# A change to a kernel

A Trainium2 kernel in raw Bass. Each change is traced through the code before it is run; then its result is given, and at the end why.

## The inputs

From the reference program:

~~~python
D_MODEL = 1024
BATCH = 1
SEQ = 128
DEPTH = 1
DEC_BATCH = 1
DEC_SEQ = 1024
PAST_LEN = 128
GRID_W = 64
ML_HEADS = 4
ML_DK = 128
ML_DV = 128
ML_WIDTH = ML_HEADS * ML_DV
HG_HEADS = 4
HG_DK = 128
HG_DV = 128
HG_WIDTH = HG_HEADS * HG_DV
AT_HEADS = 8
AT_KV_HEADS = 2
AT_GROUP = AT_HEADS // AT_KV_HEADS
AT_HD = 64
AT_WIDTH = AT_HEADS * AT_HD
N_BRANCH = 3
BRANCH_W = ML_WIDTH
FFN_HIDDEN = -(-8 * D_MODEL // (3 * 256)) * 256
CHUNK = 64
Q_BLOCK = 128
ROPE_THETA = 10000.0
EPS = 1e-6
IN_SIZES = (ML_HEADS * ML_DK, ML_HEADS * ML_DK, ML_WIDTH, ML_WIDTH, 2 * 2 * ML_HEADS,
            HG_HEADS * HG_DK, 2 * HG_HEADS * HG_DK, HG_WIDTH, HG_WIDTH,
            AT_HEADS * AT_HD, AT_KV_HEADS * AT_HD, AT_KV_HEADS * AT_HD, N_BRANCH * D_MODEL)
IN_COLS = 2 * ML_HEADS * ML_DK + 2 * ML_WIDTH + 4 * ML_HEADS + 3 * HG_HEADS * HG_DK + 2 * HG_WIDTH + (AT_HEADS + 2 * AT_KV_HEADS) * AT_HD + N_BRANCH * D_MODEL
~~~

The reference program's inputs, by name, type and shape:

~~~text
x_prompt: float32 [1, 128, 1024]
x_sample: float32 [1, 1024, 1024]
c: float32 [1, 1024]
cache_k: float32 [1, 1, 128, 2, 64]
cache_v: float32 [1, 1, 128, 2, 64]
state_ml_C: float32 [1, 1, 2, 4, 128, 128]
state_ml_n: float32 [1, 1, 2, 4, 128]
state_ml_m: float32 [1, 1, 2, 4]
state_hg_S: float32 [1, 1, 2, 4, 128, 128]
c_ctx: float32 [1024]
w_ada: float32 [1, 1024, 6144]
b_ada: float32 [1, 6144]
norm1_g: float32 [1, 1024]
norm2_g: float32 [1, 1024]
w_in: float32 [1, 1024, 8464]
ml_gate_b: float32 [1, 2, 2, 4]
ml_norm_g: float32 [1, 512]
hg_lb_logits: float32 [1, 2, 512]
hg_norm_g: float32 [1, 512]
q_norm_g: float32 [1, 64]
k_norm_g: float32 [1, 64]
w_branch: float32 [1, 3, 512, 1024]
w_out: float32 [1, 1024, 1024]
w_ffn_in: float32 [1, 1024, 5632]
w_ffn_out: float32 [1, 2816, 1024]
final_g: float32 [1024]
~~~

## The kernel

This version passes the check below. Parts that the changes do not touch are left out, as marked.

~~~python
from contextlib import ExitStack
import concourse.bass as bass
import numpy as np
from concourse import mybir
F32 = mybir.dt.float32
F32R = mybir.dt.float32r
I32 = mybir.dt.int32
BF16 = mybir.dt.bfloat16
ALU = mybir.AluOpType
ACT = mybir.ActivationFunctionType
AX = mybir.AxisListType
P = 128
D = 1024
KD = D // P
CTX, LAT = 128, 1024
T = CTX + LAT
NT = T // P
TH = T // 3
# ... lines 19 to 24 left out
FFN = 2816
NH = FFN // P
EPS = 1e-6
HALF = 256
UNIT = KD * HALF
NTB = 5
# ... lines 31 to 33 left out
GR = 32 + 4
# ... lines 35 to 37 left out
def three_passes(pe, out, lhs, rhs, first, last):
    for n, (a, b) in enumerate(HL):
        mm = pe.matmul(out, lhs[a], rhs[b], start=first and n == 0, stop=last and n == 2)
    return mm
class Core:
    pass
class Phase:
    def __init__(self, nc, tag):
        self.nc, self.tag, self.stack, self.sems = nc, tag, ExitStack(), []
    def __enter__(self):
        return self
    def __exit__(self, *a):
        self.stack.__exit__(*a)
        self.nc.clear_and_free_semaphores(self.sems)
        self.nc.all_engine_barrier()
    def sb(self, name, shape, dt=F32):
        return self.stack.enter_context(self.nc.sbuf_tensor(f"{self.tag}_{name}", shape, dt))
    def sem(self, name):
        handle = self.nc.alloc_semaphore(f"{self.tag}_{name}")
        self.sems.append(handle)
        return handle
    def block(self):
        return self.stack.enter_context(self.nc.Block())
class Chain:
    def __init__(self, eng, sem):
        self.eng, self.sem, self.n = eng, sem, 0
# ... lines 64 to 79 left out
        mm = pe.matmul(g.ps[r, bank, :], g.sc[:, k, :], w[:, k, :], start=k < 4, stop=k >= KD - 4)
# ... lines 81 to 83 left out
        mm = pe.matmul(cols[:, 8 * b + 2 * t:8 * b + 2 * t + 2], row[:, t * P:t * P + P], g.sel[:], start=True, stop=True)
# ... lines 85 to 87 left out
    bias = g.vcol[:, b0:b0 + 16].unsqueeze(2).broadcast_to([P, 16, 2])
# ... lines 89 to 93 left out
def front(nc, g):
    io, ps = g.io, g.ps
    WL = 2 * P
    WK = WL + 16
    NR = 2
    GROUPS = ((0, 1), (1, 4), (5, 4))
    with Phase(nc, "prj") as ph:
        with nc.sbuf_tensor("prj_xt", [P, NT, D], F32) as xt:
# ... lines 102 to 107 left out
        raw = [ph.sb(f"raw{i}", [P, UNIT]) for i in range(NR)]
        w = [[ph.sb(f"w{n}{i}", [P, KD * 512], F32R) for i in range(2)] for n in ("hi", "lo")]
        stage = ph.sb("tst", [P, 6 * 512])
        tst = [stage[:, 512 * i:512 * i + 512] for i in range(6)]
        junk = stage[:, 1024:2048]
# ... lines 113 to 115 left out
        ss, ms, rstd, half = (ph.sb(n, [P, NT]) for n in ("ss", "ms", "rstd", "half"))
        grow = ph.sb("grow", [98, 512])
        bias, m0 = ph.sb("bias", [GR, 2]), ph.sb("m0", [GR, 1])
# ... lines 119 to 122 left out
        rows_in, pool, squared, rstd_done = ph.sem("rows_in"), ph.sem("pool"), ph.sem("squared"), ph.sem("rstd_done")
        x_in = [ph.sem(f"x_in{i}") for i in range(4)]
# ... lines 125 to 134 left out
        dve, gin, cleared, kept, mg_done = (ph.sem(n) for n in ("dve", "gin", "cleared", "kept", "mg_done"))
# ... lines 136 to 162 left out
        block = ph.block()
        @block.sync
        def _(sp):
            def load(u, src, width):
                if u >= NR:
                    if kinds[u - NR] == "w":
                        sp.wait_ge(lo_done, w_count(u - NR))
                    else:
                        sp.wait_ge(ada_used, a_count(u - NR))
                sp.dma_start(raw[u % NR][:, 0:width], src).then_inc(raw_in[u % NR], 16)
# ... lines 173 to 229 left out
        def _(gp):
            gp.memset(g.ident[:], 0.0).then_inc(pool, 1)
            gp.memset(half[:], -0.5).then_inc(pool, 1)
            gp.wait_ge(pool, 1)
            gp.affine_select(out=g.ident[:], in_=g.ident[:], compare_op=ALU.not_equal, fill=1.0,
                             base=0, pattern=[[-1, P]], channel_multiplier=1).then_inc(ident_done, 1)
            gp.memset(g.sc[:], 0.0).then_inc(sc_clear, 1)
            gp.memset(mg[:], 0.0).then_inc(cleared, 1)
            for n, (t0, nt) in enumerate(GROUPS):
                gp.wait_ge(squared, t0 + nt)
                gp.tensor_scalar(ms[:, t0:t0 + nt], ss[:, t0:t0 + nt], 1.0 / D, EPS, ALU.mult, ALU.add).then_inc(pool, 1)
                gp.wait_ge(pool, 3 + n)
                gp.tensor_tensor(rstd[:, t0:t0 + nt], ms[:, t0:t0 + nt], half[:, t0:t0 + nt], ALU.pow).then_inc(rstd_done, 1)
            gp.wait_ge(turned, 24)
            gp.memset(keep[:], 1.0).then_inc(kept, 1)
            gp.wait_ge(kept, 1)
            gp.memset(keep[0:HEADS, 0:T:P], 0.0).then_inc(kept, 1)
            gp.memset(keep[32:GR, P - 1:T:P], 0.0).then_inc(kept, 1)
# ... lines 248 to 369 left out
            def square(i):
                if i:
                    act.wait_ge(squared, i)
                act.activation(junk, xt[:, i, :], ACT.Square, accum_out=ss[:, i:i + 1]).then_inc(squared, 1)
# ... lines 374 to 571 left out
        self.g, self.first, self.count, self.banks = g, first, count, banks
        self.raw = [ph.sb(f"graw{i}", [P, KD, P]) for i in range(2)]
        self.w = [[ph.sb(f"gw{n}{i}", [P, KD, P], F32R) for i in range(2)] for n in ("hi", "lo")]
# ... lines 575 to 577 left out
        self.hi, self.lo, self.mm, self.ev = (ph.sem(n) for n in ("ghi", "glo", "gmm", "gev"))
        self.at = {"PE": 0, "ACT": 0, "DVE": 0, "SP": 0}
    def _next(self, who, n, most):
        lo = self.at[who]
        self.at[who] = min(lo + n, most)
        return range(lo, self.at[who])
    def load(self, sp, n):
        for j in self._next("SP", n, self.count):
            if j >= 2:
                sp.wait_ge(self.lo, j - 1)
            src = self.g.io["w_bg"][self.first + j].rearrange("p (k n) -> p k n", k=KD)
            sp.dma_start(self.raw[j % 2][:], src).then_inc(self.raw_in[j % 2], 16)
# ... lines 590 to 633 left out
def mlstm(nc, g):
    io, ps = g.io, g.ps
    V1 = DK + 1
    SC, TR, CA, CB, YT, CT = range(6)
    OUT = (4, 0, 4)
    with Phase(nc, "mls") as ph:
# ... lines 640 to 655 left out
        ss, ms, rstd, half = (ph.sb(n, [P, NT]) for n in ("ss", "ms", "rstd", "half"))
# ... lines 657 to 659 left out
        sem = {n: ph.sem(n) for n in ("const", "r6", "wsl", "mol", "mask", "misc", "cols", "dx", "wsx", "qw", "smm", "pw",
                                      "kt", "kw", "cmm", "st", "omm", "dve", "y", "sq", "ss", "ms", "rstd", "yn", "ytm",
                                      "yte", "yout", "cout")}
        gates = Gates(g, ph, 0, 12, (6, 7))
        groups = range(3)
        block = ph.block()
# ... lines 666 to 725 left out
                gp.wait_ge(sem["ms"], h + 1)
                gp.tensor_tensor(rstd[:], ms[:], half[:], ALU.pow).then_inc(sem["rstd"], 1)
# ... lines 728 to 733 left out
                    pe.wait_ge(sem["pw"], 6 * h + 2 * n)
# ... lines 735 to 753 left out
            def out(h, n):
                s = h % 2
                if n == 2:
                    pe.wait_ge(sem["y"], 3 * h + 1)
                for d in range(2):
                    for j in range(3):
                        t = 3 * n + j
                        c = slice(t * P, t * P + P)
                        to = ps[:, OUT[n] + d, j * V1:j * V1 + V1]
                        mm = pe.matmul(to, ub[s][:, d, c], va[s][:, t, :], start=True, stop=t == 0)
                        if t:
                            mm = pe.matmul(to, wsb[:, d, c], st[:, d, t, :], start=False, stop=True)
                    mm.then_inc(sem["omm"], 1)
# ... lines 767 to 787 left out
                pe.wait_ge(sem["pw"], 6 * h + 6)
# ... lines 789 to 839 left out
                        act.wait_ge(sem["ss"], 3 * h + n)
# ... lines 841 to 843 left out
                act.wait_ge(sem["ss"], 3 * h + 3)
                act.activation(ms[:], ss[:], ACT.Copy, bias=EPS, scale=1.0 / DK).then_inc(sem["ms"], 1)
# ... lines 846 to 866 left out
        def _(v):
            link = Chain(v, sem["dve"])
            QS = DK ** -0.5
# ... lines 870 to 877 left out
                                               op0=ALU.mult, op1=ALU.mult).then_inc(sem["pw"], 1)
# ... lines 879 to 934 left out
                        v.wait_ge(sem["ms"], h)
                    v.tensor_reduce(ss[:, three], sq[:], AX.X, ALU.add).then_inc(sem["ss"], 1)
                gates.split(v, 2)
                v.wait_ge(sem["rstd"], h + 1)
# ... lines 939 to 947 left out
def hgrn(nc, g):
    io, ps = g.io, g.ps
    LEVELS = 8
    OUT = (4, 5, 6)
    with Phase(nc, "hgr") as ph:
# ... lines 953 to 964 left out
        ss, ms, rstd, half = (ph.sb(n, [P, NT]) for n in ("ss", "ms", "rstd", "half"))
# ... lines 966 to 968 left out
        sem = {n: ph.sem(n) for n in ("const", "mask", "hfl", "gates", "ini", "lmm", "pc", "upd", "far", "diag", "ktm", "kte",
                                      "smm", "dve", "omm", "sq", "ss", "ms", "rstd", "yn", "ytm", "yte", "yout", "cout", "st")}
        gates = Gates(g, ph, 12, 12, (7,))
        block = ph.block()
# ... lines 973 to 978 left out
            def load(h):
                s = h % 2
                if h >= 2:
                    sp.wait_ge(sem["yout"], 16 * (h - 1))
                tok = lambda c: g.tok_dram[:, h * P + c:h * P + c + P].rearrange("(t p) v -> p t v", p=P)
                for dst, src in ((q[s][:], g.feat_dram[(h + R_HQ) * P:(h + R_HQ) * P + P, :]),
                                 (va[s][:], tok(C_HI)), (hg[s][:], tok(C_HG)),
                                 (s0[s][:, 0, :], io["hg_s0"][0, h * P:h * P + P, :]),
                                 (s0[s][:, 1, :], io["hg_s0"][1, h * P:h * P + P, :]),
                                 (gn[s][:], io["hg_g"][h * P:h * P + P, :])):
                    sp.dma_start(dst, src).then_inc(loaded[s], 16)
# ... lines 990 to 1009 left out
        def _(gp):
            gp.memset(half[:], -0.5).then_inc(sem["const"], 1)
            gp.memset(ad[:], 0.0).then_inc(sem["const"], 1)
            gp.memset(am[:], 0.0).then_inc(sem["const"], 1)
            for h in range(HEADS):
                gp.wait_ge(sem["st"], 6 * h + 6)
                for d in range(2):
                    gp.dma_start(g.outs["hg_s"][d, h * P:h * P + P, :], st[:, d, 0, :]).then_inc(sem["cout"], 16)
                for n in range(3):
                    three = slice(3 * n, 3 * n + 3)
                    gp.wait_ge(sem["ms"], 3 * h + n + 1)
                    gp.tensor_tensor(rstd[:, three], ms[:, three], half[:, three], ALU.pow).then_inc(sem["rstd"], 1)
            gp.wait_ge(sem["cout"], 32 * HEADS)
# ... lines 1023 to 1133 left out
        def _(act):
# ... lines 1135 to 1140 left out
            def work(h):
# ... lines 1142 to 1166 left out
                for n in range(3):
                    for d in range(2):
                        m = 2 * n + d
                        first = 3 * n if d == 0 else 6 - 3 * n
# ... lines 1171 to 1178 left out
                    act.wait_ge(sem["ss"], 3 * h + n + 1)
                    act.activation(ms[:, 3 * n:3 * n + 3], ss[:, 3 * n:3 * n + 3], ACT.Copy, bias=EPS, scale=1.0 / DK
                                   ).then_inc(sem["ms"], 1)
# ... lines 1182 to 1199 left out
        def _(v):
# ... lines 1201 to 1209 left out
            def work(h):
# ... lines 1211 to 1240 left out
                for n in range(3):
                    for d in range(2):
                        m = 2 * n + d
                        first = 3 * n if d == 0 else 6 - 3 * n
# ... lines 1245 to 1271 left out
                        v.wait_ge(sem["ms"], 3 * h - 2 + n)
                    v.tensor_reduce(ss[:, three], sq[:], AX.X, ALU.add).then_inc(sem["ss"], 1)
# ... lines 1274 to 1279 left out
                    v.wait_ge(sem["rstd"], 3 * h + n + 1)
# ... lines 1281 to 1292 left out
def attention(nc, g):
    io, ps = g.io, g.ps
# ... lines 1295 to 1298 left out
    QS = HD ** -0.5
    with Phase(nc, "att") as ph:
# ... lines 1301 to 1304 left out
        kt = [ph.sb(f"kt{n}", [P, KV, NK * P], F32R) for n in ("hi", "lo")]
# ... lines 1306 to 1330 left out
        sem = {n: ph.sem(n) for n in names.split()}
        block = ph.block()
# ... lines 1333 to 1336 left out
        def _(sp):
            tok = lambda c, w: g.tok_dram[:, c:c + w].rearrange("(t p) v -> p t v", p=P)
            with nc.allow_non_contiguous_dma(reason="rows of 64 values"):
                sp.dma_start(kn[:].rearrange("p t h d -> p t (h d)"), tok(C_AK, KV * HD)).then_inc(sem["load"], 16)
# ... lines 1341 to 1364 left out
        def _(gp):
# ... lines 1366 to 1399 left out
        def _(pe):
# ... lines 1401 to 1471 left out
            def group(i, kv, more):
# ... lines 1473 to 1511 left out
        def _(act):
# ... lines 1513 to 1528 left out
            for c in range(AH):
                act.activation(prc[:, c * P:c * P + P], ps[:, 4 + c // G, c % G * P:c % G * P + P], ACT.Exp,
                               bias=mxc[:, c:c + 1], scale=QS).then_inc(sem["cex"], 1)
# ... lines 1532 to 1547 left out
            def group(i, kv, more):
                n = 2 * i + kv
                if more:
                    queries(use(i, 0 if kv == 0 else 3), 1 - kv)
                for j in range(NT):
                    act.wait_ge(sem["s2"], 9 * n + j + 1)
                    act.wait_ge(sem["pv"], 9 * n + j + 1)
                    act.activation(pt[j % 3][:], ps[:, ST + j % 3, :], ACT.Exp, scale=QS).then_inc(sem["ex"], 1)
                    if j == 3 and kv == 0:
                        output(use(i, 1), i)
                if more:
                    shifts(use(i, 2 if kv == 0 else 4), 1 - kv)
# ... lines 1560 to 1569 left out
        def _(v):
# ... lines 1571 to 1573 left out
            v.wait_ge(sem["load"], 64)
# ... lines 1575 to 1692 left out
def blend(nc, g):
    io, ps = g.io, g.ps
    KB, NB = 4, 3
    with Phase(nc, "mrg") as ph:
        ys = [g.ys0[:], g.zb[:, 0:8 * T].rearrange("p (k t) -> p k t", t=T)]
        raw = [g.wraw[:, 2048 * s:2048 * s + 2048] for s in range(2)]
# ... lines 1699 to 1706 left out
        free = g.merged[:].rearrange("p k t -> p (k t)")
        xin, x1, xs, hm = ([free[:, (2 * n + i) * D:(2 * n + i + 1) * D] for i in range(2)] for n in range(4))
        hm = [x.rearrange("p (k n) -> p k n", k=KD) for x in hm]
        junk = free[:, 8 * D:9 * D]
        ss, ms, rstd = (ph.sb(n, [P, NT]) for n in ("ss", "ms", "rstd"))
        half = ph.sb("half", [P, 1])
        y_in = [ph.sem(f"y_in{k}") for k in range(KB)]
        w_in = [ph.sem(f"w_in{i}") for i in range(2)]
        bg_in = [ph.sem(f"bg_in{i}") for i in range(4)]
        wo_in = [ph.sem(f"wo_in{i}") for i in range(4)]
        x_in = [ph.sem(f"x_in{i}") for i in range(2)]
        x_out = [ph.sem(f"x_out{i}") for i in range(2)]
        y_hi, y_lo, w_hi, w_lo, wo_hi, wo_lo = (ph.sem(n) for n in ("y_hi", "y_lo", "w_hi", "w_lo", "wo_hi", "wo_lo"))
        mm_done, taken, bg_sig, summed, m_hi, m_lo = (ph.sem(n) for n in ("mm_done", "taken", "bg_sig", "summed", "m_hi", "m_lo"))
        dve, g_in, o_mm, gated, x1_done, squared = (ph.sem(n) for n in ("dve", "g_in", "o_mm", "gated", "x1_done", "squared"))
        pool, rstd_done, xs_done, turned = (ph.sem(n) for n in ("pool", "rstd_done", "xs_done", "turned"))
        scaled, h_full, h_hi, h_lo = (ph.sem(n) for n in ("scaled", "h_full", "h_hi", "h_lo"))
        ahead, next_hi = ph.sem("ahead"), ph.sem("next_hi")
        block = ph.block()
        @block.sync
        def _(sp):
# ... lines 1728 to 1755 left out
        def _(gp):
            gp.memset(half[:], -0.5).then_inc(pool, 1)
            for n in range(8 * NB):
                if n >= 4:
                    gp.wait_ge(taken, n - 3)
                gp.dma_start(bg[n % 4], g.bg_dram[n * P:n * P + P, :]).then_inc(bg_in[n % 4], 16)
            for i in range(NT):
                gp.wait_ge(squared, i + 1)
                gp.tensor_scalar(ms[:, i:i + 1], ss[:, i:i + 1], 1.0 / D, EPS, ALU.mult, ALU.add).then_inc(pool, 1)
                gp.wait_ge(pool, i + 2)
                gp.tensor_tensor(rstd[:, i:i + 1], ms[:, i:i + 1], half[:], ALU.pow).then_inc(rstd_done, 1)
        @block.scalar
        def _(act):
            def branch_hi(n, k):
                act.wait_ge(y_in[k], 16 * n)
                act.activation(ys[n % 2][:, k, :], ys[n % 2][:, KB + k, :].bitcast(F32), ACT.Copy).then_inc(y_hi, 1)
            def weight_hi(n, s):
                act.wait_ge(w_in[s], 16 * n)
                act.wait_ge(mm_done, 8 * n + 4 * s - 4)
                act.activation(w[0][s], raw[s], ACT.Copy).then_inc(w_hi, 1)
            def out_hi(k):
                act.wait_ge(wo_in[k % 4], 16 * (k // 4) + 16)
                act.wait_ge(mm_done, 16 if k < 4 else 20 if k < 6 else 24)
                act.activation(wo[k][0], quarter[k % 4], ACT.Copy).then_inc(wo_hi, 1)
            def merged_hi(k):
                act.wait_ge(summed, k + 1)
                act.wait_ge(mm_done, 24)
                act.activation(h[0][:, k, :], g.merged[:, k, :], ACT.Copy).then_inc(m_hi, 1)
# ... lines 1784 to 1805 left out
            def square(i):
                act.wait_ge(x1_done, i + 1)
                act.dma_start(g.x1_dram[i * P:i * P + P, :], x1[i % 2]).then_inc(x_out[i % 2], 16)
                if i:
                    act.wait_ge(squared, i)
                act.activation(junk, x1[i % 2], ACT.Square, accum_out=ss[:, i:i + 1]).then_inc(squared, 1)
                act.wait_ge(rstd_done, i + 1)
                if i >= 2:
                    act.wait_ge(turned, i - 1)
                act.activation(xs[i % 2], x1[i % 2], ACT.Copy, scale=rstd[:, i:i + 1]).then_inc(xs_done, 1)
            def split(i):
                act.wait_ge(h_full, i + 1)
                act.activation(h[0][:, :, i * P:i * P + P], hm[i % 2][:], ACT.Copy).then_inc(h_hi, 1)
# ... lines 1819 to 1824 left out
            act.activation(g.wt[:, 0, :], raw[0], ACT.Copy).then_inc(next_hi, 1)
# ... lines 1826 to 1829 left out
        def _(v):
            link = Chain(v, dve)
            def branch_lo(n, k):
                x = ys[n % 2]
                v.wait_ge(y_hi, KB * (n - 1) + k + 1)
                v.tensor_tensor(x[:, KB + k, :], x[:, KB + k, :].bitcast(F32), x[:, k, :].bitcast(F32), ALU.subtract).then_inc(y_lo, 1)
            def weight_lo(n, s):
                v.wait_ge(w_hi, 2 * (n - 1) + s + 1)
                v.tensor_tensor(w[1][s], raw[s], w[0][s].bitcast(F32), ALU.subtract).then_inc(w_lo, 1)
            def out_lo(k):
                v.wait_ge(wo_hi, k + 1)
                v.tensor_tensor(wo[k][1], quarter[k % 4], wo[k][0].bitcast(F32), ALU.subtract).then_inc(wo_lo, 1)
            def merged_lo(k):
                v.wait_ge(m_hi, k + 1)
                if k == 4:
                    v.wait_ge(summed, KD)
                v.tensor_tensor(h[1][:, k, :], g.merged[:, k, :], h[0][:, k, :].bitcast(F32), ALU.subtract).then_inc(m_lo, 1)
            for n in range(NB):
                for t in range(8):
# ... lines 1849 to 1853 left out
                    into = g.merged[:, t, :]
                    dst = part[t % 2] if n else into
# ... lines 1856 to 1860 left out
                    if n == 2:
                        v.tensor_tensor(into, into, part[t % 2], ALU.add).then_inc(summed, 1)
# ... lines 1863 to 1879 left out
            v.wait_ge(g_in, 32)
            v.wait_ge(m_lo, KD)
            def residual(i):
                who = min(i, 1)
                v.wait_ge(o_mm, i + 1)
                if i >= 2:
                    v.wait_ge(x_out[i % 2], 16 * (i // 2))
                    v.wait_ge(xs_done, i - 1)
                v.tensor_tensor(x1[i % 2].rearrange("p (a n) -> p a n", a=2), ps[:, 2 * (i % 2):2 * (i % 2) + 2, :],
                                g1[:, who, :].rearrange("p (a n) -> p a n", a=2), ALU.mult).then_inc(gated, 1)
                v.wait_ge(gated, i + 1)
                v.wait_ge(x_in[i % 2], 16 * (i // 2) + 16)
                v.tensor_tensor(x1[i % 2], x1[i % 2], xin[i % 2], ALU.add).then_inc(x1_done, 1)
            def modulated(i):
                who = min(i, 1)
# ... lines 1895 to 1902 left out
            def split(i):
                v.wait_ge(h_hi, i + 1)
                v.tensor_tensor(h[1][:, :, i * P:i * P + P], hm[i % 2], h[0][:, :, i * P:i * P + P].bitcast(F32),
                                ALU.subtract).then_inc(h_lo, 1)
# ... lines 1907 to 1918 left out
        def _(pe):
            for m in range(8 * NB):
# ... lines 1921 to 1923 left out
                if n and t % 4 == 0:
                    pe.wait_ge(w_lo, 2 * (n - 1) + s + 1)
                if m >= 2:
                    pe.wait_ge(taken, m - 1)
                ws = [x[s].rearrange("p (k n) -> p k n", k=KB) for x in w]
                for c in range(3):
                    for k in range(KB):
                        mm = three_passes(pe, ps[:, 3 * (t % 2) + c, 0:TH], [x[:, k, t % 4 * P:t % 4 * P + P] for x in ws],
                                          [ys[n % 2][:, KB * b + k, c * TH:(c + 1) * TH] for b in range(2)], k == 0, k == KB - 1)
# ... lines 1933 to 1942 left out
            for i in range(NT):
                if i >= 2:
                    pe.wait_ge(gated, i - 1)
                for k in range(KD):
                    if i == 0:
                        pe.wait_ge(m_lo, k + 1)
                        pe.wait_ge(wo_lo, k + 1)
                    for n in range(2):
                        mm = three_passes(pe, ps[:, 2 * (i % 2) + n, :], [x[:, k, i * P:i * P + P] for x in h],
                                          [x[:, 512 * n:512 * n + 512] for x in wo[k]], k == 0, k == KD - 1)
                mm.then_inc(o_mm, 1)
                if i:
                    turn(i - 1)
            turn(NT - 1)
# ... lines 1957 to 2101 stand in the diff
                            u = 3 * n + (2, 5, 7).index(k)
                            out(j - 1, 1 - s, range(u, u + 1))
            step(0, 0, first=True)
# ... lines 2105 to 2174 stand in the diff
    with ExitStack() as stack:
        g = Core()
        g.io, g.outs = io, outs
        dram = lambda name, shape: nc.dram_tensor(name, shape, F32).ap()
        g.gate_rows = dram("gate_rows", [2, 2 * D])
        g.tok_dram = dram("tok_dram", [T, TW])
        g.feat_dram = dram("feat_dram", [NFQ * HALF, T])
        g.bg_dram = dram("bg_dram", [NBG * HALF, T])
# ... lines 2183 to 2185 left out
        g.x1_dram = dram("x1_dram", [T, D])
        sb = lambda n, s, d=F32: stack.enter_context(nc.sbuf_tensor(n, s, d))
        g.ps = stack.enter_context(nc.psum_tensor("ps", [P, 8, 512], F32))
# ... lines 2189 to 2194 left out
        def operand(hs, name):
            return [hs.enter_context(nc.sbuf_tensor(f"{name}_{n}", [P, KD, T], F32R)) for n in ("hi", "lo")]
        with ExitStack() as hs:
            with nc.sbuf_tensor("hx", [P, 2 * KD * T], F32) as g.hx:
                pass
            g.h = operand(hs, "h")
            front(nc, g)
            mlstm(nc, g)
            hgrn(nc, g)
# ... lines 2204 to 2211 stand in the diff
            pass
        g.xb = sb("xb", [P, KD, T], F32R)
        with nc.sbuf_tensor("zf", [P, 6 * D + 5 * T], F32) as g.zf:
            pass
        g.zb = sb("zb", [P, 6 * D + 5 * T], F32R)
        blend(nc, g)
# ... lines 2218 to 2224 stand in the diff
                                .reshape(n // width, P, k // P * width))
def lay_out(i):
    w_in = np.asarray(i["w_in"])[0]
    o = {}
    at = {}
    pos = 0
    for name, n in (("mq", 512), ("mk", 512), ("mv", 512), ("mo", 512), ("mg", 16), ("hq", 512), ("hf", 1024),
                    ("hi", 512), ("hg", 512), ("aq", 512), ("ak", 128), ("av", 128), ("bg", 3072)):
        at[name] = w_in[:, pos:pos + n]
        pos += n
    aq = at["aq"].reshape(D, KV, AH // KV, HD).transpose(0, 2, 1, 3).reshape(D, AH * HD)
    tok = np.concatenate([at["mv"], at["mo"], at["hi"], at["hg"], aq], axis=1)
    wt = tok.reshape(2, 4, P, NTB, 512).transpose(3, 0, 2, 1, 4).reshape(2 * NTB, P, UNIT)
    last = np.concatenate([at["ak"], at["av"], at["mg"]], axis=1)
    feat = np.concatenate([at["mq"], at["mk"], at["hq"], at["hf"]], axis=1)
    o["w_tok"] = np.ascontiguousarray(wt)
    o["w_tok_last"] = units(last, TLAST)[0]
    o["w_feat"] = units(feat, HALF)
    o["w_bg"] = units(at["bg"], P)
    wa = np.asarray(i["w_ada"])[0].reshape(D, 6, D)
    wa = np.concatenate([wa[:, 0:2], wa[:, 3:5], wa[:, 2:3], wa[:, 5:6]], axis=1).reshape(D, 6 * D)
# ... lines 2246 to 2289 left out
def kernel(**inputs):
# ... lines 2291 to 2294 left out
    io = {name[3:]: nc.dram_tensor(name, a.shape, mybir.dt.from_np(a.dtype), kind="ExternalInput").ap()
          for name, a in arrays.items()}
    outs = {name: nc.dram_tensor(f"out_{name}", shape, F32, kind="ExternalOutput").ap() for name, shape in OUTS}
    build(nc, io, outs)
    r = run_bass_kernel_spmd(nc, [arrays], core_ids=[0]).results[0]
    y_prompt, y_sample, k, v, ml_s, ml_m, hg_s = (np.asarray(r[f"out_{name}"]) for name, _ in OUTS)
# ... lines 2301 to 2305 left out
~~~

## The check

Each version is built for the chip and then run in the instruction-level simulator with its race detector on. The run must end, and the outputs must be finite and agree with the reference within bounds. A version can fail by a data race, a semaphore race, a deadlock, NaN or inf, wrong values, a read of memory that it has not written, or a refusal by the build. The simulator fills memory that was never written with NaN and refuses most reads of bytes that still belong to an earlier tile. The race detector takes semaphore waits and drains, with what follows from them, as order. Queue order serves between TensorE's matmuls and transposes, except in the row-tile case below; on another engine it does not order a compute instruction's write after an earlier compute instruction's read, whatever the distance. It also counts as data races, when nothing orders them, two engines on one PSUM bank and 32-partition quadrant, reads included; two matmuls from different row tiles of one tiling mode into one bank and quadrant; and two Pool instructions in which different Q7 cores both read or both write the same 16 partitions, the cores being counted from each operand's start partition. A wait on an engine's compute instruction covers its earlier compute instructions. Most reads of SBUF or PSUM bytes last written under another tensor's name are refused, padding included.

## Change 1, to the kernel above

~~~diff
--- before.py
+++ after.py
@@ -1957,145 +1957,253 @@
 def ffn(nc, g):
     io, ps = g.io, g.ps
     with Phase(nc, "ffn") as ph:
-        raw = [g.wraw[:, UNIT * i:UNIT * i + UNIT] for i in range(2)]
+        raw, raw1 = g.wraw[:, 0:UNIT], g.wraw[:, UNIT:2 * UNIT]
         w = [[g.wt[:, 2 * n + i, :].rearrange("p (k n) -> p k n", k=KD) for i in range(2)] for n in range(2)]
         ow = [[g.zb[:, (2 * n + i) * D:(2 * n + i + 1) * D] for i in range(2)] for n in range(2)]
-        oraw = [g.zf[:, at:at + D] for at in (5 * D + 5 * T, 4 * D)]
+        oraw, g2 = g.zf[:, 5 * D + 5 * T:6 * D + 5 * T], g.zf[:, 4 * D:5 * D]
         gate = g.zf[:, 5 * D:5 * D + T]
         a = [[g.zb[:, 5 * D + (2 * n + i + 1) * T:5 * D + (2 * n + i + 2) * T] for i in range(2)] for n in range(2)]
-        w_in = [ph.sem(f"w_in{i}") for i in range(2)]
-        o_in = [ph.sem(f"o_in{i}") for i in range(2)]
-        w_hi, w_lo, o_hi, o_lo = (ph.sem(n) for n in ("w_hi", "w_lo", "o_hi", "o_lo"))
-        gu_mm = ph.sem("gu_mm")
-        silu = ph.sem("silu")
-        prod = ph.sem("prod")
-        a_hi, a_lo = ph.sem("a_hi"), ph.sem("a_lo")
-        out_mm = ph.sem("out_mm")
-        added = ph.sem("added")
-        cleared = ph.sem("cleared")
+        pw = [g.wrawr[:, UNIT + n * D:UNIT + n * D + D] for n in range(2)]
+        pw_last = [g.wt[:, 2 * n, 0:D] for n in range(2)]
+        fg, g2p = g.wraw[:, 0:D], g.wraw[:, D:2 * D]
+        xp, junk = g.wtf[:, 0, D:2 * D], g.wtf[:, 2, D:2 * D]
+        ss, ms, rstd = (ph.sb(n, [P, NT]) for n in ("ss", "ms", "rstd"))
+        half = ph.sb("half", [P, 1])
+        pool, mean_done = ph.sem("pool"), ph.sem("mean_done")
+        w_in, o_in = ph.sem("w_in"), ph.sem("o_in")
+        w_hi, w_lo, p_hi, p_lo, o_gated, o_hi, o_lo = (ph.sem(n) for n in ("w_hi", "w_lo", "p_hi", "p_lo", "o_gated", "o_hi", "o_lo"))
+        gu_mm, silu, prod, a_hi, a_lo = (ph.sem(n) for n in ("gu_mm", "silu", "prod", "a_hi", "a_lo"))
+        out_mm, added, cleared, x1_in, g2_in, last_in = (ph.sem(n) for n in ("out_mm", "added", "cleared", "x1_in", "g2_in", "last_in"))
+        prompt, squared, rstd_done, y_done, y_out = (ph.sem(n) for n in ("prompt", "squared", "rstd_done", "y_done", "y_out"))
         GATE, UP, OUT = 0, 3, 6
+        L, LS = NH - 1, 1
+        LATE = (0, 3, 1, 4)
         block = ph.block()
         @block.sync
         def _(sp):
-            def load(j, s, wait=True):
-                if wait:
-                    sp.wait_ge(w_lo, j - 1)
-                sp.dma_start(raw[s], io["w_ffn_in"][bass.ds(j, 1)].rearrange("a p n -> (a p) n")).then_inc(w_in[s], 16)
-                if wait:
-                    sp.wait_ge(o_lo, j - 1)
-                sp.dma_start(oraw[s], io["w_ffn_out"][bass.ds(j * P, P), :]).then_inc(o_in[s], 16)
-            for s in range(2):
-                sp.sem_inc(w_in[s], 16)
-            sp.sem_inc(o_in[0], 16)
-            sp.dma_start(oraw[1], io["w_ffn_out"][P:2 * P, :]).then_inc(o_in[1], 16)
-            with sp.Fori(0, NH // 2 - 1) as i:
-                for s in range(2):
-                    load(2 * i + s + 2, s)
+            def load(j):
+                sp.wait_ge(w_lo, j)
+                sp.dma_start(raw, io["w_ffn_in"][bass.ds(j, 1)].rearrange("a p n -> (a p) n")).then_inc(w_in, 16)
+            def load_out(j):
+                sp.wait_ge(o_lo, j)
+                sp.dma_start(oraw, io["w_ffn_out"][bass.ds(j * P, P), :]).then_inc(o_in, 16)
+            sp.sem_inc(w_in, 32)
+            sp.sem_inc(o_in, 16)
+            sp.dma_start(g2, g.gate_rows[1, D:2 * D].partition_broadcast(P)).then_inc(g2_in, 16)
+            for i in range(0, LAT // P, 4):
+                sp.dma_start(g.acc[:, 1 + i:5 + i, :],
+                             g.x1_dram[P + i * P:P + (i + 4) * P, :].rearrange("(t p) d -> p t d", p=P)).then_inc(x1_in, 16)
+            with sp.Fori(0, NH - 2) as i:
+                load(i + 2)
+                load_out(i + 1)
+            sp.wait_ge(o_lo, L)
+            sp.dma_start(oraw, io["w_ffn_out"][L * P:L * P + P, :]).then_inc(o_in, 16)
+            sp.wait_ge(w_lo, NH)
+            sp.dma_start(g2p, g.gate_rows[0, D:2 * D].partition_broadcast(P)).then_inc(last_in, 16)
+            sp.dma_start(fg, io["final_g"].partition_broadcast(P)).then_inc(last_in, 16)
+            sp.wait_ge(gu_mm, 6 * L)
+            sp.dma_start(xp, g.x1_dram[0:P, :]).then_inc(last_in, 16)
+            for i in range(NT):
+                sp.wait_ge(y_done, i + 1)
+                dst = g.outs["y_sample"][i * P - P:i * P, :] if i else g.outs["y_prompt"]
+                sp.dma_start(dst, g.acc[:, i, :]).then_inc(y_out, 16)
+            sp.wait_ge(y_out, 16 * NT)
         @block.gpsimd
         def _(gp):
-            gp.memset(g.acc, 0.0).then_inc(cleared, 1)
-        def times(j, s):
-            return 8 * j + 16 - 8 * s
+            gp.memset(g.acc[:, 0, :], 0.0).then_inc(cleared, 1)
+            gp.memset(half[:], -0.5).then_inc(pool, 1)
+            gp.wait_ge(pool, 1)
+            for i in range(NT):
+                gp.wait_ge(mean_done, i + 1)
+                gp.tensor_tensor(rstd[:, i:i + 1], ms[:, i:i + 1], half[:], ALU.pow).then_inc(rstd_done, 1)
         @block.scalar
         def _(act):
             act.sem_inc(silu, 3)
-            def w_split(j, s, wait=True):
-                act.wait_ge(w_in[s], times(j, s))
-                if wait:
+            def w_split(j, s, first=False):
+                act.wait_ge(w_in, 16 * j + 16)
+                if not first:
                     act.wait_ge(gu_mm, 6 * j - 6)
-                act.activation(w[0][s].rearrange("p k n -> p (k n)"), raw[s], ACT.Copy).then_inc(w_hi, 1)
-            def step(j, s, first=False, last=False):
-                if not last:
-                    w_split(j + 1, 1 - s, not first)
+                act.activation(w[0][s].rearrange("p k n -> p (k n)"), raw1 if first else raw, ACT.Copy).then_inc(w_hi, 1)
+            def gated(j, t, n, first=False):
+                act.wait_ge(gu_mm, 6 * j + n + 1)
+                if not first:
+                    act.wait_ge(a_lo, 3 * j + t - 2)
+                act.activation(gate[:, t * TH:t * TH + TH], ps[:, GATE + t, 0:TH], ACT.Silu).then_inc(silu, 1)
+            def a_split(j, s, t):
+                act.wait_ge(prod, 3 * j + t + 4)
+                act.activation(a[0][s][:, t * TH:t * TH + TH], gate[:, t * TH:t * TH + TH], ACT.Copy).then_inc(a_hi, 1)
+            def prompt_hi(j, s, into, first=False):
+                act.wait_ge(o_in, 16 * j + 16)
+                if first:
+                    act.wait_ge(w_lo, 2)
+                else:
+                    act.wait_ge(out_mm, 18 * j - 16)
+                act.activation(into, oraw, ACT.Copy).then_inc(p_hi, 1)
+            def out_hi(j, s, first=False):
+                act.wait_ge(o_gated, j + 1)
+                if not first:
+                    act.wait_ge(added, 18 * j - 16)
+                act.activation(ow[0][s], oraw, ACT.Copy).then_inc(o_hi, 1)
+            def step(j, s, first=False):
+                w_split(j + 1, 1 - s, first)
                 for t in range(3):
-                    act.wait_ge(gu_mm, 6 * j + t + 1)
-                    if not first:
-                        act.wait_ge(a_lo, 3 * j + t - 2)
-                    act.activation(gate[:, t * TH:t * TH + TH], ps[:, GATE + t, 0:TH], ACT.Silu).then_inc(silu, 1)
+                    gated(j, t, t, first)
                     if t == 0:
-                        act.wait_ge(o_in[s], times(j, s))
-                        if not first:
-                            act.wait_ge(added, 18 * j - 16)
-                        act.activation(ow[0][s], oraw[s], ACT.Copy).then_inc(o_hi, 1)
+                        prompt_hi(j, s, pw[0], first)
+                    if t == 1:
+                        out_hi(j, s, first)
                 for t in range(3):
-                    act.wait_ge(prod, 3 * j + t + 4)
-                    act.activation(a[0][s][:, t * TH:t * TH + TH], gate[:, t * TH:t * TH + TH], ACT.Copy).then_inc(a_hi, 1)
+                    a_split(j, s, t)
             act.sem_inc(w_hi, 1)
             step(0, 0, first=True)
             with act.Fori(0, NH // 2 - 1) as i:
                 for s in range(2):
                     step(2 * i + 1 + s, 1 - s)
-            step(NH - 1, 1, last=True)
+            act.wait_ge(gu_mm, 6 * L)
+            act.wait_ge(o_in, 16 * NH)
+            act.activation(pw_last[0], oraw, ACT.Copy).then_inc(p_hi, 1)
+            out_hi(L, LS)
+            for t in range(3):
+                gated(L, t, 2 * t)
+                a_split(L, LS, t)
+            for i in range(NT):
+                if i:
+                    act.wait_ge(added, 18 * (L - 1) + 2 * i + 4)
+                else:
+                    act.wait_ge(prompt, 4)
+                act.activation(junk, g.acc[:, i, :], ACT.Square, scale=1.0 / 32.0, accum_out=ss[:, i:i + 1]).then_inc(squared, 1)
+                act.wait_ge(squared, i + 1)
+                act.activation(ms[:, i:i + 1], ss[:, i:i + 1], ACT.Copy, bias=EPS).then_inc(mean_done, 1)
         @block.vector
         def _(v):
             v.sem_inc(prod, 3)
             v.sem_inc(added, 2)
-            def w_split(j, s):
+            def w_split(j, s, first=False):
                 v.wait_ge(w_hi, j + 1)
-                v.tensor_tensor(w[1][s].rearrange("p k n -> p (k n)"), raw[s],
+                v.tensor_tensor(w[1][s].rearrange("p k n -> p (k n)"), raw1 if first else raw,
                                 w[0][s].rearrange("p k n -> p (k n)").bitcast(F32), ALU.subtract).then_inc(w_lo, 1)
-            def add(j, us):
+            def add(n, u, bank):
+                dst = g.acc[:, u // 2, u % 2 * 512:u % 2 * 512 + 512]
+                v.wait_ge(out_mm, n + u + 1)
+                v.tensor_tensor(dst, dst, ps[:, bank, :], ALU.add).then_inc(added, 1)
+            def adds(j, us):
                 for u in us:
-                    dst = g.acc[:, u // 2, u % 2 * 512:u % 2 * 512 + 512]
-                    v.wait_ge(out_mm, 18 * j + u + 1)
-                    v.tensor_tensor(dst, dst, ps[:, OUT + u % 2, :], ALU.add).then_inc(added, 1)
-            def times_up(j, t):
+                    add(18 * j, u, OUT + u % 2)
+            def prompt_lo(j, s, hi, lo):
+                v.wait_ge(p_hi, j + 1)
+                v.tensor_tensor(lo, oraw, hi.bitcast(F32), ALU.subtract).then_inc(p_lo, 1)
+                v.wait_ge(p_lo, j + 1)
+                v.tensor_tensor(oraw, oraw, g2, ALU.mult).then_inc(o_gated, 1)
+            def out_lo(j, s):
+                v.wait_ge(o_hi, j + 1)
+                v.tensor_tensor(ow[1][s], oraw, ow[0][s].bitcast(F32), ALU.subtract).then_inc(o_lo, 1)
+            def times_up(j, t, n):
                 r = slice(t * TH, t * TH + TH)
-                v.wait_ge(gu_mm, 6 * j + t + 4)
+                v.wait_ge(gu_mm, 6 * j + n + 1)
                 v.wait_ge(silu, 3 * j + t + 4)
                 v.tensor_tensor(gate[:, r], gate[:, r], ps[:, UP + t, 0:TH], ALU.mult).then_inc(prod, 1)
             def a_split(j, s, t):
                 r = slice(t * TH, t * TH + TH)
                 v.wait_ge(a_hi, 3 * j + t + 1)
                 v.tensor_tensor(a[1][s][:, r], gate[:, r], a[0][s][:, r].bitcast(F32), ALU.subtract).then_inc(a_lo, 1)
-            def step(j, s, first=False, last=False):
+            def step(j, s, first=False):
                 if not first:
-                    add(j - 1, range(0, 3))
-                if not last:
-                    w_split(j + 1, 1 - s)
+                    adds(j - 1, range(0, 3))
+                w_split(j + 1, 1 - s, first)
                 if not first:
-                    add(j - 1, range(3, 6))
-                v.wait_ge(o_hi, j + 1)
-                v.tensor_tensor(ow[1][s], oraw[s], ow[0][s].bitcast(F32), ALU.subtract).then_inc(o_lo, 1)
+                    adds(j - 1, range(3, 6))
+                prompt_lo(j, s, pw[0], pw[1])
                 if not first:
-                    add(j - 1, range(6, 9))
+                    adds(j - 1, range(6, 9))
+                out_lo(j, s)
                 for t in range(3):
                     u = 9 + 3 * t
                     if not first:
-                        add(j - 1, range(u, u + 2))
-                    times_up(j, t)
+                        adds(j - 1, range(u, u + 2))
+                    times_up(j, t, 3 + t)
                     if not first:
-                        add(j - 1, range(u + 2, u + 3))
+                        adds(j - 1, range(u + 2, u + 3))
                     a_split(j, s, t)
             v.sem_inc(w_lo, 1)
+            v.wait_ge(g2_in, 16)
+            step(0, 0, first=True)
             v.wait_ge(cleared, 1)
-            step(0, 0, first=True)
+            v.wait_ge(x1_in, 32)
             with v.Fori(0, NH // 2 - 1) as i:
                 for s in range(2):
                     step(2 * i + 1 + s, 1 - s)
-            step(NH - 1, 1, last=True)
-            add(NH - 1, range(18))
+            def last_add(u):
+                add(18 * (L - 1), u, OUT + u % 2 if u < 9 else LATE[(u - 9) % 4])
+            def residual():
+                v.wait_ge(last_in, 48)
+                v.wait_ge(added, 18 * (L - 1) + 4)
+                v.tensor_tensor(g.acc[:, 0, :], g.acc[:, 0, :], g2p, ALU.mult).then_inc(prompt, 2)
+                v.wait_ge(prompt, 2)
+                v.tensor_tensor(g.acc[:, 0, :], g.acc[:, 0, :], xp, ALU.add).then_inc(prompt, 2)
+            def norm(i):
+                v.wait_ge(rstd_done, i + 1)
+                v.scalar_tensor_tensor(out=g.acc[:, i, :], in0=g.acc[:, i, :], scalar=rstd[:, i:i + 1], in1=fg,
+                                       op0=ALU.mult, op1=ALU.mult).then_inc(y_done, 1)
+            prompt_lo(L, LS, pw_last[0], pw_last[1])
+            out_lo(L, LS)
+            times_up(L, 0, 1)
+            a_split(L, LS, 0)
+            last_add(0)
+            last_add(1)
+            residual()
+            last_add(2)
+            times_up(L, 1, 3)
+            a_split(L, LS, 1)
+            last_add(3)
+            last_add(4)
+            norm(0)
+            last_add(5)
+            last_add(6)
+            last_add(7)
+            norm(1)
+            last_add(8)
+            times_up(L, 2, 5)
+            a_split(L, LS, 2)
+            last_add(9)
+            norm(2)
+            last_add(10)
+            last_add(11)
+            norm(3)
+            last_add(12)
+            last_add(13)
+            norm(4)
+            last_add(14)
+            last_add(15)
+            norm(5)
+            last_add(16)
+            last_add(17)
+            for i in (6, 7, 8):
+                norm(i)
         @block.tensor
         def _(pe):
             def out(j, s, us):
                 for u in us:
                     tile = u // 2
                     if u == 0:
+                        pe.wait_ge(p_lo, j + 1)
+                    if u == 2:
                         pe.wait_ge(o_lo, j + 1)
                     if u % 6 == 0:
                         pe.wait_ge(a_lo, 3 * j + u // 6 + 1)
                     pe.wait_ge(added, 18 * j + u + 1)
+                    ws = [pw[0], pw[1]] if u < 2 else [x[s] for x in ow]
                     three_passes(pe, ps[:, OUT + u % 2, :], [x[s][:, tile * P:tile * P + P] for x in a],
-                                 [x[s][:, u % 2 * 512:u % 2 * 512 + 512] for x in ow], True, True).then_inc(out_mm, 1)
+                                 [x[:, u % 2 * 512:u % 2 * 512 + 512] for x in ws], True, True).then_inc(out_mm, 1)
+            def group(j, s, up, t, k):
+                return three_passes(pe, ps[:, (UP if up else GATE) + t, 0:TH], [x[s][:, k, up * P:up * P + P] for x in w],
+                                    [x[:, k, t * TH:t * TH + TH] for x in g.h], k == 0, k == KD - 1)
             def step(j, s, first=False):
                 pe.wait_ge(w_lo, j + 1)
                 for n in range(6):
                     t = n % 3
                     pe.wait_ge(silu if n < 3 else prod, 3 * j + t + 1)
                     for k in range(KD):
-                        mm = three_passes(pe, ps[:, (GATE if n < 3 else UP) + t, 0:TH],
-                                          [x[s][:, k, n // 3 * P:n // 3 * P + P] for x in w],
-                                          [x[:, k, t * TH:t * TH + TH] for x in g.h], k == 0, k == KD - 1)
+                        mm = group(j, s, n // 3, t, k)
                         if k == KD - 1:
                             mm.then_inc(gu_mm, 1)
                         if k in (2, 5, 7) and not first:
@@ -2105,70 +2213,38 @@
             with pe.Fori(0, NH // 2 - 1) as i:
                 for s in range(2):
                     step(2 * i + 1 + s, 1 - s)
-            step(NH - 1, 1)
-            out(NH - 1, 1, range(18))
-def finish(nc, g):
-    io = g.io
-    with Phase(nc, "fin") as ph:
-        x1 = g.yf
-        free = g.xf[:].rearrange("p k t -> p (k t)")
-        g2, fg = free[:, 0:2 * D].rearrange("p (a n) -> p a n", a=2), free[:, 2 * D:3 * D]
-        out = [free[:, (3 + i) * D:(4 + i) * D] for i in range(3)]
-        junk = free[:, 6 * D:7 * D]
-        ss, ms, rstd = (ph.sb(n, [P, NT]) for n in ("ss", "ms", "rstd"))
-        half = ph.sb("half", [P, 1])
-        g_in, x_in, y_out = ph.sem("g_in"), [ph.sem(f"x_in{i}") for i in range(3)], ph.sem("y_out")
-        gated, summed, squared, pool, rstd_done, y_done = (ph.sem(n) for n in ("gated", "summed", "squared", "pool",
-                                                                             "rstd_done", "y_done"))
-        y_outs = [ph.sem(f"y_out{i}") for i in range(3)]
-        block = ph.block()
-        @block.sync
-        def _(sp):
-            for who in range(2):
-                sp.dma_start(g2[:, who, :], g.gate_rows[who, D:2 * D].partition_broadcast(P)).then_inc(g_in, 16)
-            for n in range(3):
-                sp.dma_start(x1[:, 3 * n:3 * n + 3, :],
-                             g.x1_dram[3 * n * P:3 * (n + 1) * P, :].rearrange("(t p) d -> p t d", p=P)).then_inc(x_in[n], 16)
-            sp.dma_start(fg, io["final_g"].partition_broadcast(P)).then_inc(g_in, 16)
-            for i in range(NT):
-                sp.wait_ge(y_done, i + 1)
-                dst = g.outs["y_sample"][i * P - P:i * P, :] if i else g.outs["y_prompt"]
-                sp.dma_start(dst, out[i % 3]).then_inc(y_outs[i % 3], 16)
-            for s in y_outs:
-                sp.wait_ge(s, 48)
-        @block.gpsimd
-        def _(gp):
-            gp.memset(half[:], -0.5).then_inc(pool, 1)
-            for i in range(NT):
-                gp.wait_ge(squared, i + 1)
-                gp.tensor_scalar(ms[:, i:i + 1], ss[:, i:i + 1], 1.0 / D, EPS, ALU.mult, ALU.add).then_inc(pool, 1)
-                gp.wait_ge(pool, i + 2)
-                gp.tensor_tensor(rstd[:, i:i + 1], ms[:, i:i + 1], half[:], ALU.pow).then_inc(rstd_done, 1)
-        @block.scalar
-        def _(act):
-            for i in range(NT):
-                act.wait_ge(summed, i + 1)
-                if i:
-                    act.wait_ge(squared, i)
-                act.activation(junk, x1[:, i, :], ACT.Square, accum_out=ss[:, i:i + 1]).then_inc(squared, 1)
-        @block.vector
-        def _(v):
-            def total(i):
-                v.tensor_tensor(g.acc[:, i, :], g.acc[:, i, :], g2[:, min(i, 1), :], ALU.mult).then_inc(gated, 1)
-                v.wait_ge(x_in[i // 3], 16)
-                v.wait_ge(gated, i + 1)
-                v.tensor_tensor(x1[:, i, :], x1[:, i, :], g.acc[:, i, :], ALU.add).then_inc(summed, 1)
-            v.wait_ge(g_in, 48)
-            total(0)
-            total(1)
-            for i in range(NT):
-                if i + 2 < NT:
-                    total(i + 2)
-                v.wait_ge(rstd_done, i + 1)
-                if i >= 3:
-                    v.wait_ge(y_outs[i % 3], 16 * (i // 3))
-                v.scalar_tensor_tensor(out=out[i % 3], in0=x1[:, i, :], scalar=rstd[:, i:i + 1], in1=fg,
-                                       op0=ALU.mult, op1=ALU.mult).then_inc(y_done, 1)
+            def last_out(u):
+                tile, n = u // 2, slice(u % 2 * 512, u % 2 * 512 + 512)
+                if u == 0:
+                    pe.wait_ge(p_lo, NH)
+                    pe.wait_ge(o_lo, NH)
+                if u % 6 == 0:
+                    pe.wait_ge(a_lo, 3 * L + u // 6 + 1)
+                if u < 9:
+                    bank = OUT + u % 2
+                    pe.wait_ge(added, 18 * (L - 1) + u + 1)
+                else:
+                    bank = LATE[(u - 9) % 4]
+                    if u >= 13:
+                        pe.wait_ge(added, 18 * (L - 1) + u - 1)
+                for j in (L - 1, L):
+                    s = j % 2
+                    ws = [x[s] for x in ow] if u >= 2 else pw if j < L else pw_last
+                    mm = three_passes(pe, ps[:, bank, :], [x[s][:, tile * P:tile * P + P] for x in a],
+                                      [x[:, n] for x in ws], j < L, j == L)
+                mm.then_inc(out_mm, 1)
+            pe.wait_ge(w_lo, NH)
+            for n in range(6):
+                up, t = n % 2, n // 2
+                pe.wait_ge(prod if up else silu, 3 * L + t + 1)
+                for k in range(KD):
+                    mm = group(L, LS, up, t, k)
+                    if k == KD - 1:
+                        mm.then_inc(gu_mm, 1)
+                    if n >= 3 and k in (2, 5, 7):
+                        last_out(3 * (n - 3) + (2, 5, 7).index(k))
+            for u in range(9, 18):
+                last_out(u)
 OUTS = [("y_prompt", [CTX, D]), ("y_sample", [LAT, D]), ("k", [CTX, KV * HD]), ("v", [CTX, KV * HD]),
         ("ml_s", [2, HEADS * P, DK + 1]), ("ml_m", [HEADS, 2]), ("hg_s", [2, HEADS * P, DK])]
 def build(nc, io, outs):
@@ -2204,8 +2280,12 @@
         with nc.sbuf_tensor("yf", [P, NT, D], F32) as g.yf:
             pass
         g.ys0 = sb("ys0", [P, KD, T], F32R)
+        with nc.sbuf_tensor("wtf", [P, 4, UNIT], F32) as g.wtf:
+            pass
         g.wt = sb("wt", [P, 4, UNIT], F32R)
-        g.wraw = sb("wraw", [P, 2 * UNIT])
+        with nc.sbuf_tensor("wraw", [P, 2 * UNIT], F32) as g.wraw:
+            pass
+        g.wrawr = sb("wrawr", [P, 2 * UNIT], F32R)
         attention(nc, g)
         g.merged = sb("merged", [P, KD, T])
         with nc.sbuf_tensor("xf", [P, KD, T], F32) as g.xf:
@@ -2218,7 +2298,6 @@
         g.h = [g.ys0, g.xb]
         g.acc = g.merged[:].rearrange("p k t -> p (k t)").rearrange("p (t d) -> p t d", d=D)
         ffn(nc, g)
-        finish(nc, g)
 def units(a, width):
     k, n = a.shape
     return np.ascontiguousarray(a.reshape(k // P, P, n // width, width).transpose(2, 1, 0, 3)
~~~

### Trace

1. Hunks in order.
   - `ffn` declarations: one `raw` plus `raw1`; one `oraw` at zf 5D+5T; `g2` at zf 4D; `pw` in `wrawr` at 2048 and up; `pw_last` in wt rows 0 and 2, columns 0:D; `fg`, `g2p` in wraw 0:2D; `xp`, `junk` in wtf rows 0 and 2, columns D:2D; small `ss`, `ms`, `rstd`, `half`; new semaphores.
   - SP: loads, x1 into `acc`, tail loads, output stores. Pool: clears `acc[:,0]`, does the powers.
   - ACT, DVE and PE: gated out-weights, a prompt path, and a merged last step with banks LATE=(0,3,1,4).
   - `finish` is removed with its call.
   - `build`: adds `wtf`, and makes `wraw` an alias of `wrawr`.

2. Constants: NH=2816/128=22, L=21, LS=1, UNIT=2048, TH=384. The loops `Fori(0, NH // 2 - 1)` give 10 trips of 2, so steps 1 to 20 follow step 0; j=21 is handled by the tail.

3. Do the loads meet the right data? `sp.sem_inc(w_in, 32)` covers units 0 and 1. `load(2)` waits w_lo>=2, and `load(21)` waits w_lo>=21. w_lo starts at 1 and each split adds 1, so the previous unit has left `raw` each time and only one DMA is in flight on w_in. `w_split(j)` waits 16j+16: unit 2 needs 48, unit 21 needs 352=32+20*16. On oraw, `load_out(j)` for 1..20 waits o_lo>=j, then the explicit load of 21 waits o_lo>=21. Counts agree.

4. Can `pw` overwrite `raw1` while it is read? The first `prompt_hi` does `act.wait_ge(w_lo, 2)`, which follows the DVE subtract of raw1 and, through w_hi, the ACT copy. DVE's write of pw[1] waits p_hi>=1, so it is ordered after its own earlier read. Later trips: `act.wait_ge(out_mm, 18 * j - 16)`; at j=1 that is 2, the two prompt matmuls of j=0; at j=20 it is 344=18*19+2. Closed.

5. Is the in-place multiply of oraw ordered? The subtract increments p_lo, and `v.wait_ge(p_lo, j + 1)` precedes the multiply; ACT's read in `prompt_hi` is behind p_hi. `out_hi` waits o_gated>=j+1 and added>=18j-16, meaning all adds of j-2 (added starts at 2), which frees ow slot s. `out_lo` waits o_hi. The reload waits o_lo. Sound.

6. Does `acc` start right? Tile 0 is memset and `cleared` waited; tiles 1..8 arrive by two DMAs with `x1_in` waited to 32 before the first add in step 1. The old version memset all of `acc` right after the same barrier, over blend's x1 buffers, so x1's outgoing stores had to be finished there; the lines with that wait are left out.

7. Middle trip, j=10: PE u=0 waits p_lo>=10 and a_lo>=28, both from step 9; u=2 waits o_lo>=10. ACT `prompt_hi(10)` waits out_mm 164, produced after n=0, k=5 of PE step 10. DVE performs adds 0..2, w_split, adds 3..5, then prompt_lo; PE's u=5 needs only the add of u=3. No cycle in the loop.

8. Tail memory. pw_last, xp and junk lie in slot 0, last used by j=20; ACT and SP wait gu_mm>=126=6*21, and DVE is ordered by p_hi>=22. fg and g2p wait w_lo>=22. Bank 0 for u=9 needs silu(L,0), covered by a_lo>=64 at u=0; banks 1 and 4 are covered by a_lo>=65 at u=6. For u=13, added>=372 means ten last adds, u=9 included. Each tail group starts at j=20 and stops at j=21 in its own bank. No conflict.

9. Does the tail make progress across engines? The ACT order is:
   ```
   for t in range(3):
       gated(L, t, 2 * t)
       a_split(L, LS, t)
   for i in range(NT): ... Square ... mean_done
   ```
   DVE order: times_up 0, a_split 0, last_add 0 and 1, residual, last_add 2, times_up 1, a_split 1, last_add 3 and 4, `norm(0)`, last_add 5 to 7, `norm(1)`, last_add 8, and only then `times_up(L, 2, 5)`.

   `norm(0)` does `v.wait_ge(rstd_done, 1)`. Only Pool increments rstd_done, after `gp.wait_ge(mean_done, 1)`. Only ACT increments mean_done, in the loop over i, which comes after `a_split(L, LS, 2)`.

10. The values for that a_split: `act.wait_ge(prod, 3 * j + t + 4)` is 63+2+4=69. prod starts at 3, gains 63 over steps 0..20 to reach 66, then 67 at times_up(L,0) and 68 at times_up(L,1). The 69th comes from `times_up(L, 2, 5)`, which sits behind `norm(0)` on DVE's in-order queue. ACT is a strict FIFO, as the Trainium skill's PSUM page says, so Square(0) cannot pass the waiting a_split.

    So ACT waits on DVE, DVE on Pool, and Pool on ACT. Could another increment of prod, mean_done or rstd_done break it? Within ffn, prod is touched by the `v.sem_inc(prod, 3)` start and `times_up`; the other two have one producer each. None does.

11. Is the point reached? last_add(4) needs PE's u=4 in group n=4, whose waits (silu>=66, added>=365) are met by adds 0..2. residual needs last_in 48, whose SP waits are w_lo 22 and gu_mm 126. So DVE arrives at `norm(0)`, on every schedule.

12. Remaining places: the SP stores wait on y_done, which never rises. `scalar_tensor_tensor` and Pool's `pow` have SBUF operands only. `finish` took its own waits with it, and no wait in ffn refers to its semaphores.

13. Weighing: memory order and counts hold up to the tail, with no earlier race or unwritten read in the printed lines. The three-engine cycle at `norm(0)` is certain. Forecast: the run hangs in the last step of ffn.

Verdict before the run: it deadlocks (chance of passing: 3 in 100).

### Result

The version deadlocked.

~~~text
DeadlockException: Deadlock detected!
simulate(): machine quiescent with 67 timeline(s) still parked — deadlock:
  core 0 I-14819: parked on SemWait { wait: SyncWait { sync_type: semaphore, id: 125, ant_name: Some("ffn_y_done"), wait_mode: sem_ge_imm, wait_value: Some(1), wait_reg: None }, receive_overhead_ns: 0 }
  core 0 I-14843: parked on SemWait { wait: SyncWait { sync_type: semaphore, id: 101, ant_name: Some("ffn_mean_done"), wait_mode: sem_ge_imm, wait_value: Some(1), wait_reg: None }, receive_overhead_ns: 35 }
  core 0 I-15032: parked on SemWait { wait: SyncWait { sync_type: semaphore, id: 113, ant_name: Some("ffn_prod"), wait_mode: sem_ge_imm, wait_value: Some(69), wait_reg: None }, receive_overhead_ns: 8 }
[cut]
~~~

## Trying a fix

Steps 9 and 10 found this: `ffn_prod` 69, `ffn_mean_done` 1 and `ffn_y_done` 1 are the ACT, Pool and SP ends of it; the message is cut before DVE. Squares 0 and 1 must precede `gated(L, 2, 4)` on ACT, which keeps DVE's early norms.

~~~diff
--- before.py
+++ after.py
@@ -2064,8 +2064,5 @@
             act.activation(pw_last[0], oraw, ACT.Copy).then_inc(p_hi, 1)
             out_hi(L, LS)
-            for t in range(3):
-                gated(L, t, 2 * t)
-                a_split(L, LS, t)
-            for i in range(NT):
+            def mean(i):
                 if i:
                     act.wait_ge(added, 18 * (L - 1) + 2 * i + 4)
@@ -2075,4 +2072,12 @@
                 act.wait_ge(squared, i + 1)
                 act.activation(ms[:, i:i + 1], ss[:, i:i + 1], ACT.Copy, bias=EPS).then_inc(mean_done, 1)
+            for t in range(3):
+                gated(L, t, 2 * t)
+                a_split(L, LS, t)
+                if t == 1:
+                    mean(0)
+                    mean(1)
+            for i in range(2, NT):
+                mean(i)
         @block.vector
         def _(v):
~~~

Square(0) needs `prompt` 4 and Square(1) needs `added` 366, reached by `last_add(3)`; both precede `norm(0)` on DVE. Afterwards `gated(L, 2, 4)` needs `gu_mm` 131 from PE's n=4, and `times_up(L, 2, 5)` needs `silu` 69, which ACT then supplies. Later squares need adds that DVE has already made before each norm. `junk` uses the already freed slot 0. A race in the tail or in left-out lines that the hang hid is the remaining risk. Chance of passing: 85 in 100.

The patched version passed the check.

The run confirms that the cycle is gone and that the rest of the tail ends with right values; the patched version was not run on a chip. The patch cures the fault and keeps the early norms. "Squares 0 and 1 must precede `gated(L, 2, 4)`" is too strong: they need only precede `a_split(L, LS, 2)`. SP's wait for `ffn_y_done` hangs behind the cycle and is no part of it: no engine in the cycle waits on SP there. Moving `norm(0)` and `norm(1)` behind DVE's `a_split(L, LS, 2)` is another place to mend.

## Why change 1 failed

The deciding rule is the Trainium skill's strict FIFO for ScalarE, VectorE and GpSimdE: a waiting instruction is not overtaken. Before the change the norms stood in `finish`, a phase of its own after `ffn`, so no product of the last step was queued behind a norm. A chip would hang on the same waits, by that FIFO rule; not run.

The trace in hindsight. Steps 9 and 10 decided it: the ACT and DVE orders side by side, then the count of `prod`, one short of what ACT wants.

One slip, in step 11: "whose waits (silu>=66, added>=365) are met by adds 0..2". Only `added` 365 = 362 + 3 comes from those adds; `silu` 66 is 3 + 63, complete after step 20.

The other counts hold on recount, 344, 372 and 352 among them. Step 6 left one doubt to left-out lines, blend's stores of x1 before `acc` is reloaded. The patched version does not touch that code, and the passing run met no fault there.

To carry over. When several engines' queues wait on one another in hand-written order, write each in-order queue's list side by side and check that no wait's producer is behind, on its own queue, something that needs, directly or through other queues, a later item of the waiter's queue.
